# A change to a kernel

A Trainium2 kernel in raw Bass for eight cores. Each change is traced through the code before it is run; then its result is given, and at the end why.

## The inputs

From the reference program:

~~~python
D_MODEL = 1024
BATCH = 8
SEQ = 2048
DEPTH = 2
GRID_W = 64
CTX_LEN = 256
RET_HEADS = 4
RET_DIM = 64
RET_W = RET_HEADS * RET_DIM
RET_CHUNK = 128
MLA_HEADS = 8
MLA_NOPE = 64
MLA_ROPE = 32
MLA_V = 64
MLA_Q_RANK = 256
MLA_KV_RANK = 128
MLA_W = MLA_HEADS * MLA_V
POOL_GROUPS = 4
POOL_WINDOWS = (2, 4, 8, 16)
POOL_W = D_MODEL - RET_W - MLA_W
POOL_GDIM = POOL_W // POOL_GROUPS
MIX_W = RET_W + MLA_W + POOL_W
IN_SIZES = (RET_W, RET_W, RET_W, RET_W, MLA_Q_RANK, MLA_KV_RANK, MLA_ROPE, POOL_W)
IN_W = sum(IN_SIZES)
D_FF = 4 * D_MODEL
Q_BLOCK = 128
ROPE_BASE = 10000.0
EPS = 1e-6
def setup_inputs(seed: int = 0) -> dict:
    key = jax.random.key(seed)
    ks = jax.random.split(key, 20)
    f32 = jnp.float32
    def nrm(k, shape, fan_in):
        return jax.random.normal(k, shape, f32) * (fan_in ** -0.5)
    def gain(k, shape):
        return 1.0 + 0.02 * jax.random.normal(k, shape, f32)
    base = 1.0 - 2.0 ** (-5.0 - jnp.arange(RET_HEADS, dtype=f32))
    logit = jnp.log(base) - jnp.log1p(-base)
    ret_decay_logit = jnp.broadcast_to(logit, (DEPTH, 2, RET_HEADS)) + 0.1 * jax.random.normal(ks[12], (DEPTH, 2, RET_HEADS), f32)
    return {
        "x": jax.random.normal(ks[0], (BATCH, SEQ, D_MODEL), f32),
        "c": jax.random.normal(ks[1], (BATCH, D_MODEL), f32),
        "ctx": jax.random.normal(ks[2], (BATCH, CTX_LEN, D_MODEL), f32),
        "c_ctx": jax.random.normal(ks[3], (D_MODEL,), f32),
        "w_ada": nrm(ks[4], (DEPTH, D_MODEL, 6 * D_MODEL), D_MODEL),
        "b_ada": 0.01 * jax.random.normal(ks[5], (DEPTH, 6 * D_MODEL), f32),
        "norm_mix": gain(ks[6], (DEPTH, D_MODEL)),
        "w_in": nrm(ks[7], (DEPTH, D_MODEL, IN_W), D_MODEL),
        "q_norm": gain(ks[8], (DEPTH, MLA_Q_RANK)),
        "w_uq": nrm(ks[9], (DEPTH, MLA_Q_RANK, MLA_HEADS * (MLA_NOPE + MLA_ROPE)), MLA_Q_RANK),
        "kv_norm": gain(ks[10], (DEPTH, MLA_KV_RANK)),
        "w_ukv": nrm(ks[11], (DEPTH, MLA_KV_RANK, MLA_HEADS * (MLA_NOPE + MLA_V)), MLA_KV_RANK),
        "ret_decay_logit": ret_decay_logit,
        "w_pool": nrm(ks[13], (DEPTH, POOL_GROUPS, POOL_GDIM, POOL_GDIM), POOL_GDIM),
        "pool_scale": 1.0 + 0.1 * jax.random.normal(ks[14], (DEPTH, POOL_W), f32),
        "w_out": nrm(ks[15], (DEPTH, MIX_W, D_MODEL), MIX_W),
        "norm_mlp": gain(ks[16], (DEPTH, D_MODEL)),
        "w_ff1": nrm(ks[17], (DEPTH, D_MODEL, D_FF), D_MODEL),
        "w_ff2": nrm(ks[18], (DEPTH, D_FF, D_MODEL), D_FF),
        "norm_final": gain(ks[19], (D_MODEL,)),
    }
~~~

## The kernel

This version passes the check below. Parts that the changes do not touch are left out, as marked.

~~~python
import numpy as np
from contextlib import ExitStack
import concourse.bass as bass
import concourse.mybir as mybir
from concourse.bass_utils import run_bass_kernel_spmd
F32 = mybir.dt.float32
BF16 = mybir.dt.bfloat16
ALU = mybir.AluOpType
AF = mybir.ActivationFunctionType
AX = mybir.AxisListType
D = 1024
T = 2304
NT = 18
BLK = [(0, 256), (256, 512), (768, 512), (1280, 512), (1792, 512)]
EPS = 1e-6
SCALE_MLA = 96.0 ** -0.5
B_ORDER = [1, 0] + list(range(17, 1, -1))
# ... lines 18 to 21 left out
    def at(self, *key):
        return (self.sem, 0) if Sig.counting else (self.sem, self.n[key])
    def tick(self, *key):
        if Sig.counting:
            assert key not in self.n, key
            self.total += self.step
            self.n[key] = self.total
        else:
            self.told += self.step
            assert self.n[key] == self.told, (key, self.n[key], self.told)
        return self.sem, self.step
class Counting:
    def wait_ge(self, *a, **k):
        return self
# ... lines 36 to 55 left out
def qblocks(l):
    return [0, 1, 2, 3, 4] if l == 0 else [1, 2, 3, 4]
# ... lines 58 to 62 left out
    order = qorder(l)
# ... lines 64 to 69 left out
    for qi, bi in enumerate(order):
# ... lines 71 to 88 left out
def build_nc():
# ... lines 90 to 112 left out
    def bank(b, p0, p1, c0, c1):
        if b < 4:
            o = 512 * (b % 2)
            return ps2[b // 2][p0:p1, o + c0:o + c1]
        if b < 7:
            return ps1[b - 4][p0:p1, c0:c1]
        return psT32[p0:p1, c0:c1]
# ... lines 120 to 122 left out
    H = ar.alloc("H", [128, 8, T], BF16)
# ... lines 124 to 138 left out
    A12 = [ar.alloc("A1", [128, 2, 8, 2], F32), ar.alloc("A2", [128, 2, 8, 2], F32)]
    AF_ = ar.alloc("AFin", [128, 8], F32)
    lg = ar.alloc("lg", [128, 2, 2, 4], F32)
    lg2 = ar.alloc("lg2", [128, 2, 2, 2], F32)
    ones2 = ar.alloc("ones2", [128, 128], BF16)
    small = ar.alloc("small", [128, 64], F32)
    epsb = ar.alloc("epsb", [128, 4], F32)
    base = ar.off
    def own(name, shape, dt, off):
        return ar.alloc(name, shape, dt, off=base + off)
    WqA = own("WqA", [128, 8, 512], BF16, 0)
# ... lines 150 to 152 left out
    kr = own("kr", [128, 2, T], BF16, 16384)
    vbt = own("vbt", [128, NT, 256], BF16, 25600)
    Sbf = own("Sbf", [128, NT, 2, 2, 64], BF16, 34816)
    t1f = [own("t1f", [128, 512], F32, 44032 + 2048 * i) for i in range(2)]
    t2f = [own("t2f", [128, 512], F32, 48128 + 2048 * i) for i in range(2)]
# ... lines 158 to 160 left out
    Sf = [own("Sf", [128, 2, 64], F32, 52480 + 512 * i) for i in range(4)]
    Wv = own("Wv", [128, 8, 256], BF16, 54528)
    SD = [own("SD", [128, 2, 2, 2, 128], BF16, 54528 + 2048 * i) for i in range(2)]
    rope = [own("rope", [128, 2, 512], F32, 58624 + 4096 * i) for i in range(2)]
    kt = own("kt", [128, 4, 256], BF16, 66816)
    vw = [own("vw", [128, 512], BF16, 68864 + 1024 * i) for i in range(4)]
    mconst = own("mconst", [128, 4, 128], F32, 72960)
# ... lines 168 to 174 stand in the diff
    sqr = own("sqr", [128, 2, 512], BF16, 75008)
    gs = own("gs", [128, 2, 512], F32, 77056)
    l1 = own("l1", [128, 2, 512], F32, 81152)
# ... lines 178 to 184 stand in the diff
    Wu = own("Wu", [128, 8, 256], BF16, 0)
    Wout_p = own("Wout_p", [128, 2, 1024], BF16, 4096)
# ... lines 187 to 213 left out
    vaug = ar.alloc("vaug", [128, NT, 4, 192], BF16)
    qTh = [ar.alloc("qTh", [128, 512], BF16) for _ in range(QRING)]
    PT = [ar.alloc("PT", [128, 1024], BF16) for _ in range(3)]
    mixm = [ar.alloc("mixm", [128, 4, 512], BF16) for _ in range(2)]
# ... lines 218 to 224 stand in the diff
    wada1 = own("wada", [128, 8, 1024], BF16, 79872)
    ost = [own("ost", [128, 512], F32, 79872 + 2048 * i) for i in range(4)]
    stack = ExitStack()
    def sig(name, step=1):
        return Sig(stack.enter_context(nc.semaphore(name)), step)
    x_in = [sig("x_in%d" % b, 16) for b in range(5)]
    const_in = sig("const_in", 16)
    wada_in = [sig("wada_in%d" % i, 16) for i in range(2)]
    wk_in, wq_in, wg_in, woutr_in = sig("wk_in", 16), sig("wq_in", 16), sig("wg_in", 16), sig("woutr_in", 16)
# ... lines 234 to 236 left out
    ang_in = [sig("angles_in%d" % i, 16) for i in range(2)]
    wuq_in, wukv_in, woutm_in = sig("wuq_in", 16), sig("wukv_in", 16), sig("woutm_in", 16)
    w1_in = [sig("w1_in%d" % i, 16) for i in range(3)]
    w2_in = [sig("w2_in%d" % i, 16) for i in range(3)]
    out_done = [sig("out_done%d" % i, 16) for i in range(4)]
    consts_set = sig("consts_set")
# ... lines 243 to 249 stand in the diff
    pl_pe, pl_act, pl_dve = sig("pool_pe"), sig("pool_act"), sig("pool_dve")
    mp_pe, mp_act, mp_dve = sig("mlaproj_pe"), sig("mlaproj_act"), sig("mlaproj_dve")
    kv_pe, kv_act, kv_dve = sig("kv_pe"), sig("kv_act"), sig("kv_dve")
    s_done, p_done, pv_done, side_pe = sig("s_done"), sig("p_done"), sig("pv_done"), sig("side_pe")
    at_dve, ones_set = sig("att_dve"), sig("ones_set")
# ... lines 255 to 257 left out
    ost_done = sig("ost_done")
# ... lines 259 to 266 left out
    def mod(l, vi, c, w):
        return modT[:, l, vi * 8 + c, w:w + 1]
    def xblk(c, bi):
        t0, n = BLK[bi]
        return X[:, c, t0:t0 + n]
# ... lines 272 to 276 left out
        sp.dma_start(out=cst[:, :], in_=cst_d).then_inc(*const_in.tick())
# ... lines 278 to 281 left out
        sp.dma_start(out=Wvf[:, :, :], in_=w_in_d[l].rearrange("(k p) n -> p k n", p=128)[:, :, 512:768]
                     ).then_inc(*wvf_in.tick(l))
    def sp_x(sp, bi):
        t0, n = BLK[bi]
        sp.dma_start(out=X[:, :, t0:t0 + n], in_=xT_d.rearrange("(c p) t -> p c t", p=128)[:, :, t0:t0 + n]
                     ).then_inc(*x_in[bi].tick())
# ... lines 288 to 370 left out
    def tiles_of(bi):
        return [0, 1] if bi == 0 else list(range(4 * bi - 2, 4 * bi + 2))
    def outs(l):
        return [4, 3, 2, 1] + ([0] if l == 0 else [])
# ... lines 375 to 377 left out
    def pool_wk(pool, l):
        wv = w_in_d[l].rearrange("(k p) n -> p k n", p=128)
        if l:
            pool.wait_ge(*ada_mm.at(1, 5))
        pool.dma_start(out=WkA[:, :, 0:256], in_=wv[:, :, 256:512]).then_inc(*wk_in.tick(l, 0))
        pool.dma_start(out=WkA[:, :, 256:512], in_=wv[:, :, 1984:2240]).then_inc(*wk_in.tick(l, 1))
    def pool_wq(pool, l):
        wv = w_in_d[l].rearrange("(k p) n -> p k n", p=128)
        if l:
            pool.wait_ge(*ff2_done.at(0, 6, 4, 7))
        else:
            pool.wait_ge(*h_done.at(0, 0, 4, 7))
        pool.dma_start(out=WqA[:, :, 0:256], in_=wv[:, :, 0:256]).then_inc(*wq_in.tick(l, 0))
# ... lines 391 to 401 stand in the diff
        what, bi = RT_USES[i]
        if i == 2 or i == 3:
            sp.wait_ge(*k_dve.at(l, "t", i - 1, 1))
# ... lines 405 to 411 stand in the diff
        sp.dma_start(out=rope[r][:, :, :], in_=ropeR_d.rearrange("p (a t) -> p a t", a=2)[:, :, (bi - 1) * 512:bi * 512]
                     ).then_inc(*rope_in[r].tick(l, what, bi))
# ... lines 414 to 427 left out
        sp.dma_start(out=mconst[:, :, :], in_=mconst_d.rearrange("p (a i) -> p a i", a=4)).then_inc(*rtab_in.tick(l, 0))
        sp.dma_start(out=efree[:, :, :], in_=efree_d.rearrange("p (a i) -> p a i", a=2)).then_inc(*rtab_in.tick(l, 1))
# ... lines 430 to 477 left out
        ts = tiles_of(bi) if bi < 5 else []
        return [ts[0:2], ts[2:4]]
    def pe_states(pe, l):
# ... lines 481 to 520 left out
        for bi in range(5):
# ... lines 522 to 524 left out
                keys(bi + 1)
            if l == 0 and bi < 3:
# ... lines 527 to 533 stand in the diff
                for p in range(2):
# ... lines 535 to 540 stand in the diff
                if half == 0:
                    pe.wait_ge(*k_act.at(l, "kt", bi))
                sums(bi, half)
    def act_states(act, l):
        def values(bi, half):
            if pairs_of(bi)[half]:
                tb = pairs_of(bi)[half][1]
                act.wait_ge(*k_pe.at(l, "v", tb))
                act.activation(out=vbt[:, tb - 1:tb + 1, :],
                               in_=bank(4 + half, 0, 128, 0, 512).rearrange("p (a e) -> p a e", a=2),
                               func=AF.Copy).then_inc(*k_act.tick(l, "v", tb))
# ... lines 552 to 559 left out
        for bi in range(5):
# ... lines 561 to 572 left out
            for half in range(2):
                if bi < 4:
                    values(bi + 1, half)
                if pairs_of(bi)[half]:
# ... lines 577 to 579 left out
                    act.activation(out=Ust[:, tb - 1:tb + 1, :, :], in_=u5[:, :, :, 1, :],
                                   func=AF.Copy).then_inc(*k_act.tick(l, "ub", tb))
# ... lines 582 to 607 stand in the diff
            for p in range(2):
                dve.wait_ge(*k_pe.at(l, "k", bi, p))
                dve_rope(dve, k_dve, l, "k", bi, p, 2 * p, kr[:, p, t0:t0 + n], "kr")
        def values(bi, half):
            for j, tb in enumerate(pairs_of(bi)[half]):
                dve.wait_ge(*k_act.at(l, "v", tb + 1 - j))
# ... lines 614 to 616 left out
                dve.tensor_tensor(out=vw[tb % 4][:, :].rearrange("p (h d e) -> p h d e", h=4, d=2),
                                  in0=bc(pv, 2, [128, 4, 2, 64]), in1=bc(wk2[:, :, :], 3, [128, 4, 2, 64]),
                                  op=ALU.mult).then_inc(*k_dve.tick(l, "vw", tb))
# ... lines 620 to 627 left out
        for bi in range(5):
# ... lines 629 to 635 left out
            for half in range(2):
                for j, tb in enumerate(pairs_of(bi)[half]):
                    if j == 0:
                        dve.wait_ge(*k_act.at(l, "ub", tb + 1))
                    if tb >= 4:
                        dve.wait_ge(*sf_copied.at(l, tb - 4))
                    for p in range(2):
                        c0 = j * 256 + p * 128
                        u = bank(6, 0, 128, c0, c0 + 64)
                        if tb == 0:
                            dve.tensor_copy(out=Sf[0][:, p, :], in_=u).then_inc(*k_dve.tick(l, "sf", tb, p))
                            continue
                        dve.wait_ge(*k_dve.at(l, "sf", tb - 1, p))
                        dve.scalar_tensor_tensor(out=Sf[tb % 4][:, p, :], in0=Sf[(tb - 1) % 4][:, p, :],
                                                 scalar=G2[:, 0, p:p + 1], in1=u, op0=ALU.mult,
# ... lines 651 to 659 stand in the diff
                dve.scalar_tensor_tensor(out=Ust[:, tb, p, :], in0=Ust[:, s, p, :], scalar=G2[:, 1, p:p + 1],
                                         in1=Ust[:, tb, p, :], op0=ALU.mult,
# ... lines 662 to 708 stand in the diff
                        q0, c0 = (h % 2) * 64, (2 * c + h // 2) * 128
                        ins = pe.matmul(bank(sb[h % 2], 0, 128, c0, c0 + 128),
                                        kr[q0:q0 + 64, h // 2, tb * 128:(tb + 1) * 128],
# ... lines 712 to 741 stand in the diff
                    inter = [(d_, s) for d_, s in ((0, tb - 1 if tb else None), (1, slot_b(tb))) if s is not None]
                    for d_, s in inter:
                        ins = pe.matmul(bank(2 + p, q0, q0 + 64, c * 128, c * 128 + 128), Sbf[q0:q0 + 64, s, d_, p, :],
# ... lines 745 to 756 stand in the diff
    def pair(b, n):
        return ps2[b // 2][:, :].rearrange("p (a i) -> p a i", a=2)[:, :, 0:n]
    def act_outs(act, l):
        order = outs(l)
        def gate(i):
            bi = order[i]
            n = BLK[bi][1]
# ... lines 764 to 770 stand in the diff
        for i, bi in enumerate(order):
# ... lines 772 to 785 stand in the diff
        for i in range(4, len(upairs(l))):
# ... lines 787 to 806 stand in the diff
                                            in0=qr[i % 2][:, p, 0:nt * 128].rearrange("p (c i) -> p c i", c=nt),
                                            in1=bc(tabQ[:, d_, p, :], 1, [128, nt, 128]), op=ALU.mult)
            ins.then_inc(*o_dve.tick(l, "qb", bi))
        def gate(i):
            bi = order[i]
            n = BLK[bi][1]
            dve.wait_ge(*o_act.at(l, "l2", bi))
            dve.scalar_tensor_tensor(out=both(l2, n), in0=both(l2, n), scalar=0.5, in1=both(l1, n), op0=ALU.mult,
                                     op1=ALU.add).then_inc(*o_dve.tick(l, "cm", bi))
        def finish(i):
            bi = order[i]
            n = BLK[bi][1]
            dve.wait_ge(*o_act.at(l, "r", bi))
# ... lines 820 to 832 stand in the diff
                    dve.wait_ge(*o_pe.at(l, "o", order[i - 1]))
                for par in range(2):
                    dve.tensor_tensor(out=SD[g][:, par, :, :, :],
# ... lines 836 to 867 stand in the diff
                       ).then_inc(*woutp_in.tick(l))
        pool.wait_ge(*o_pe.at(l, "g", last))
# ... lines 870 to 874 left out
        tb = upairs(l)[i]
# ... lines 876 to 882 left out
    def act_u(act, l, i):
        tb = upairs(l)[i]
        act.wait_ge(*pl_pe.at(l, "u", i))
        act.activation(out=utok[:, tb:tb + 2, :], in_=bank(4 + i % 4, 0, 128, 0, 512).rearrange("p (a e) -> p a e", a=2),
                       func=AF.Copy).then_inc(*pl_act.tick(l, "u", i))
    def pe_pool(pe, l):
        order = qblocks(l)
        nu = len(upairs(l))
        def fold(half):
            for p in range(2):
                for par in range(2):
                    b = 2 * p + par
# ... lines 895 to 903 stand in the diff
        def pooled(i):
            bi = order[i]
            for p in range(2):
# ... lines 907 to 911 left out
                for j, tb in enumerate(tiles_of(bi)):
                    first, last = tb in (0, 2), tb in (1, NT - 1)
# ... lines 914 to 958 left out
        order = qblocks(l)
        for i, bi in enumerate(order):
# ... lines 961 to 971 left out
    def dve_pool(dve, l):
        for half in range(2):
            for p in range(2):
                for par in range(2):
                    b = 2 * p + par
                    dve.wait_ge(*pl_pe.at(l, "fold", half, b))
                    dve.tensor_copy(out=Wc[64 * par:64 * par + 64, p, half * 512:half * 512 + 512],
                                    in_=bank(b, 64 * par, 64 * par + 64, 0, 512)).then_inc(*pl_dve.tick(l, "fold", half, b))
# ... lines 980 to 982 left out
        for bi in qblocks(l):
# ... lines 984 to 986 left out
        if l == 0:
# ... lines 988 to 994 stand in the diff
                       ).then_inc(*wm2_in.tick(l))
    ANGLES = [("p", bi) for bi in range(1, 5)] + [("q", bi) for bi in range(1, 5)]
    def sp_angles(sp, l, what, bi):
        i = ANGLES.index((what, bi))
        if i >= 2:
            was, b0 = ANGLES[i - 2]
            sp.wait_ge(*(mp_dve.at(l, b0, "r2") if was == "p" else at_dve.at(l, "r1", b0, 1)))
        sp.dma_start(out=rq[i % 2][:, :, :], in_=ropeM_d.rearrange("p (a t) -> p a t", a=2)[:, :, (bi - 1) * 512:bi * 512]
                     ).then_inc(*ang_in[i % 2].tick(l, what, bi))
# ... lines 1004 to 1007 left out
        for bi in range(1, 5):
# ... lines 1009 to 1012 left out
        for bi in range(5):
# ... lines 1014 to 1048 left out
        for bi in range(5):
# ... lines 1050 to 1068 left out
        for bi in range(5):
# ... lines 1070 to 1115 left out
        old = qorder(l)[i // 8]
# ... lines 1117 to 1122 left out
        for bi in qorder(l):
# ... lines 1124 to 1145 left out
        for i, (what, j, bi) in enumerate(KV):
# ... lines 1147 to 1158 left out
        for i, (what, j, bi) in enumerate(KV):
# ... lines 1160 to 1171 left out
        for i, (what, j, bi) in enumerate(KV):
# ... lines 1173 to 1199 left out
        order = qorder(l)
# ... lines 1201 to 1292 left out
    def dve_att(dve, l):
        dve_kv(dve, l)
        order = qorder(l)
# ... lines 1296 to 1298 left out
        for st in att_steps(l):
# ... lines 1300 to 1322 left out
            elif st[0] == "qn":
                bi, j = st[1:]
                n = BLK[bi][1]
                b, _ = side.take("qn", bi, j)
# ... lines 1327 to 1332 left out
            elif st[0] == "fin":
# ... lines 1334 to 1338 left out
                dve.reciprocal(out=rden[o0:o0 + 64, 0:n],
                               in_=bank(4 + h % 2, d0, d0 + 64, 0, n)).then_inc(*at_dve.tick(l, "rden", bi, h))
                dve.wait_ge(*at_dve.at(l, "rden", bi, h))
                if qi >= 2 and h == 0:
                    dve.wait_ge(*side_pe.at(l, "w", order[qi - 2], 7))
                dve.tensor_tensor(out=mixm[qi % 2][o0:o0 + 64, h // 2, 0:n], in0=bank(4 + h % 2, o0, o0 + 64, 0, n),
                                  in1=rden[o0:o0 + 64, 0:n], op=ALU.mult).then_inc(*at_dve.tick(l, "mix", bi, h))
            elif st[0] == "w":
                bi, oc = st[1:]
                if bi != order[-1]:
                    b, _ = side.take("x", bi, oc)
# ... lines 1350 to 1355 stand in the diff
    def mlp_jobs(l):
        return [(g, bi) for g in range(8) for bi in qblocks(l)]
# ... lines 1358 to 1360 left out
    def norm_prev(key, back=1):
        i = norm_seq().index(key)
        return norm_seq()[i - back] if i >= back else None
    def ahead(l, k):
        return (l, 1, qblocks(l)[k]) if k < len(qblocks(l)) else None
# ... lines 1366 to 1368 left out
    def pool_mlp(pool, l):
        last = qorder(l)[-1]
        for g in range(8):
            s = g % 3
            if g == 0:
# ... lines 1374 to 1379 stand in the diff
            pool.dma_start(out=W1[s][:, :, :],
                           in_=w_ff1_d[l].rearrange("(k p) n -> p k n", p=128)[:, :, g * 512:(g + 1) * 512]
                           ).then_inc(*w1_in[s].tick(l, g))
            pool.dma_start(out=W2[s][:, :, :],
                           in_=w_ff2_d[l, g * 512:(g + 1) * 512, :].rearrange("(k p) n -> p k n", p=128)
# ... lines 1385 to 1390 stand in the diff
        for k in range(len(jobs) + 1):
            if k < len(jobs):
# ... lines 1393 to 1400 left out
    def norm_bufs(key):
        i = norm_seq().index(key) % 2
        if key[:2] == (0, 0):
            return n_sq, n_rs[i], n_tf, 7
        return m_sq, m_rs[i], m_tf, 0 if key in (ahead(0, 0), ahead(1, 0)) else 7
    def pe_norm_block(pe, key):
        n = BLK[key[2]][1]
        sq, _, _, b = norm_bufs(key)
# ... lines 1409 to 1414 left out
    def act_norm_squares(act, key):
        l, p, bi = key
        t0, n = BLK[bi]
        if norm_prev(key):
            act.wait_ge(*ss_done.at(*norm_prev(key)))
        if p == 1:
            act.wait_ge(*at_dve.at(l, "x", bi, 7))
# ... lines 1422 to 1425 left out
        act.activation(out=norm_bufs(key)[0][:, :, 0:n], in_=X[:, :, t0:t0 + n], func=AF.Square).then_inc(*sq_done.tick(*key))
    def act_norm_root(act, key):
        l, p, bi = key
        n = BLK[bi][1]
# ... lines 1430 to 1450 stand in the diff
        _, rs, tf, _ = norm_bufs(key)
        dve.wait_ge(*rs_done.at(*key))
# ... lines 1453 to 1459 stand in the diff
                    dve.wait_ge(*out_done[c % 4].at(*was))
# ... lines 1461 to 1473 stand in the diff
        u = 0
        last = qorder(l)[-1]
        for k in range(len(jobs) + 2):
            if k < len(jobs):
# ... lines 1478 to 1483 left out
                if g == 0:
                    pe.wait_ge(*h_done.at(l, 1, bi, 7))
# ... lines 1486 to 1569 left out
    def sp_final(sp):
        bs = qblocks(1)
# ... lines 1572 to 1578 stand in the diff
            sp.wait_ge(*out_done[i].at(bs[-1], 4 + i))
    def pe_program(pe):
# ... lines 1581 to 1618 left out
    def pool_program(pool):
# ... lines 1620 to 1623 left out
        for l in range(2):
# ... lines 1625 to 1635 left out
                pool_ada(pool, 0, 5)
# ... lines 1637 to 1645 stand in the diff
            sp_ret(sp, l)
# ... lines 1647 to 1755 left out
~~~

## The check

Each version is built for the chip and then run in the instruction-level simulator with its race detector on. The run must end, and the outputs must be finite and agree with the reference within bounds. A version can fail by a data race, a semaphore race, a deadlock, NaN or inf, wrong values, a read of memory that it has not written, or a refusal by the build. The simulator fills memory that was never written with NaN and refuses most reads of bytes that still belong to an earlier tile.

## Change 1, to the kernel above

~~~diff
--- before.py
+++ after.py
@@ -168,7 +168,7 @@
     efree = own("efree", [128, 2, 128], F32, 75008)
     mtmp = own("mtmp", [128, 2, 128], F32, 76032)
     WkA = own("WkA", [128, 8, 512], BF16, 79872)
-    Ust = own("Ust", [128, NT, 2, 64], F32, 88064)
+    Ust = own("Ust", [128, NT, 2, 64], F32, 89344)
     Wvf = own("Wvf", [128, 8, 256], F32, 88064)
     qr = [own("qr", [128, 2, 512], BF16, 66816 + 2048 * i) for i in range(2)]
     qd = [own("qd", [128, 2, 512], BF16, 70912 + 2048 * i) for i in range(2)]
@@ -178,7 +178,7 @@
     l2 = own("l2", [128, 2, 512], F32, 85248)
     mixr = own("mixr", [128, 2, T], BF16, 89344)
     n_sq = own("sq", [128, 8, 512], BF16, 0)
-    n_tf = [own("tmpf", [128, 512], F32, 8192 + 2048 * i) for i in range(2)]
+    n_tf = [own("tmpf", [128, 512], F32, 8192 + 2048 * i) for i in range(3)]
     n_rs = [own("rs", [128, 512], F32, (77056, 14336)[i]) for i in range(2)]
     wada0 = [own("wada", [128, 8, 1024], BF16, 16384 + 16384 * i) for i in range(2)]
     wadaP = own("wada", [128, 8, 1024], BF16, 67584)
@@ -218,7 +218,7 @@
     W1 = [own("W1", [128, 8, 512], BF16, (0, 34816, 51200)[i]) for i in range(3)]
     W2 = [own("W2", [128, 4, 1024], BF16, (8192, 43008, 59392)[i]) for i in range(3)]
     m_sq = own("sq", [128, 8, 512], BF16, 18432)
-    m_tf = [own("tmpf", [128, 512], F32, 26624 + 2048 * i) for i in range(2)]
+    m_tf = [own("tmpf", [128, 512], F32, (26624, 28672, 16384)[i]) for i in range(3)]
     m_rs = [own("rs", [128, 512], F32, 30720 + 2048 * i) for i in range(2)]
     rl = [own("rl", [128, 512], F32, 67584 + 2048 * i) for i in range(2)]
     h1 = [own("h1", [128, 4, 512], BF16, 71680 + 4096 * i) for i in range(2)]
@@ -243,7 +243,7 @@
     small_act, small_dve = sig("small_act"), sig("small_dve")
     ada_mm, mod_set, a_set = sig("ada_mm"), sig("mod_set"), sig("a_set")
     sq_done, ss_done, ln_done, rs_done = sig("sq_done"), sig("ss_done"), sig("ln_done"), sig("rs_done")
-    tf_done, h_done = sig("tf_done"), sig("h_done")
+    tf_done, h_done = {0: sig("tf_done_dve"), 1: sig("tf_done_pool")}, sig("h_done")
     rt_act, rt_dve = sig("rettab_act"), sig("rettab_dve")
     k_pe, k_act, k_dve, sf_copied = sig("states_pe"), sig("states_act"), sig("states_dve"), sig("states_copied")
     o_pe, o_act, o_dve = sig("retout_pe"), sig("retout_act"), sig("retout_dve")
@@ -391,11 +391,17 @@
         pool.dma_start(out=WqA[:, :, 256:512], in_=wv[:, :, 1728:1984]).then_inc(*wq_in.tick(l, 1))
         pool.dma_start(out=Wg[:, :, :], in_=wv[:, :, 768:1024]).then_inc(*wg_in.tick(l))
     def pool_ret(pool, l):
-        for tb in range(NT):
-            if tb == 6 and l == 0:
+        if l == 0:
+            pool_norm_block(pool, (0, 0, 0))
+            pool_norm_block(pool, (0, 0, 1))
+        for bi in range(5):
+            if l == 0 and bi < 3:
+                pool_norm_block(pool, (0, 0, bi + 2))
+            for tb in tiles_of(bi):
+                pool.wait_ge(*k_dve.at(l, "sf", tb, 1))
+                pool.tensor_copy(out=Sbf[:, tb, 0, :, :], in_=Sf[tb % 4][:, :, :]).then_inc(*sf_copied.tick(l, tb))
+            if l == 0 and bi == 2:
                 pool_wq(pool, l)
-            pool.wait_ge(*k_dve.at(l, "sf", tb, 1))
-            pool.tensor_copy(out=Sbf[:, tb, 0, :, :], in_=Sf[tb % 4][:, :, :]).then_inc(*sf_copied.tick(l, tb))
     RT_USES = [("k", 1), ("k", 2), ("k", 3), ("k", 4), ("q", 2), ("q", 1)]
     RT_BUF = [0, 1, 0, 1, 1, 0]
     def sp_rope(sp, l, i):
@@ -405,7 +411,7 @@
         elif i == 4:
             sp.wait_ge(*o_dve.at(l, "t", 4, 1))
         elif i == 5:
-            sp.wait_ge(*o_dve.at(l, "t", 3, 1))
+            sp.wait_ge(*o_dve.at(l, "t", 3, 0))
         elif l:
             sp.wait_ge(*ff2_done.at(0, 5, 4, 7))
         r = RT_BUF[i]
@@ -527,7 +533,7 @@
                 pe.wait_ge(*ln_done.at(0, 0, bi + 2))
             elif l and bi == 0:
                 pe.wait_ge(*ln_done.at(1, 0, 4))
-            pe.wait_ge(*(k_dve.at(l, "kr", bi) if bi else k_dve.at(l, "t", 0, 1)))
+            pe.wait_ge(*(k_dve.at(l, "kr", bi, 1) if bi else k_dve.at(l, "t", 0, 1)))
             if bi:
                 pe.wait_ge(*k_act.at(l, "kt", bi - 1))
             for j, tb in enumerate(tiles_of(bi)):
@@ -535,6 +541,9 @@
                     ins = pe.transpose(psT[:, j * 256 + p * 128:j * 256 + p * 128 + 128],
                                        kr[:, p, tb * 128:(tb + 1) * 128], ident[:, :])
             ins.then_inc(*k_pe.tick(l, "tr", bi))
+            if bi == 4:
+                pe.wait_ge(*wq_in.at(l, 1))
+                pe_queries(pe, l, 0, 0)
             for half in range(2):
                 if bi < 4:
                     values(bi + 1, half)
@@ -582,26 +591,26 @@
                 if l == 0 and bi < 2 and half == 0:
                     act_norm_squares(act, (0, 0, bi + 3))
         act_ret_decays(act, l)
-        for bi in (0, 4, 3, 2, 1):
-            ts = tiles_of(bi)
-            act.wait_ge(*k_dve.at(l, "sb", ts[0], 1))
-            act.activation(out=Sbf[:, ts[0]:ts[-1] + 1, 1, :, :], in_=Ust[:, ts[0]:ts[-1] + 1, :, :],
-                           func=AF.Copy).then_inc(*k_act.tick(l, "sb", bi))
+        act_back(act, l, 0)
+        act_back(act, l, 4)
+    def act_back(act, l, bi):
+        ts = tiles_of(bi)
+        act.wait_ge(*k_dve.at(l, "sb", ts[0], 1))
+        act.activation(out=Sbf[:, ts[0]:ts[-1] + 1, 1, :, :], in_=Ust[:, ts[0]:ts[-1] + 1, :, :],
+                       func=AF.Copy).then_inc(*k_act.tick(l, "sb", bi))
     def dve_rope(dve, sg, l, what, bi, p, ba, out, key):
         n = BLK[bi][1]
         if bi == 0:
             dve.tensor_copy(out=out, in_=bank(ba, 0, 128, 0, n)).then_inc(*sg.tick(l, "t", bi, p))
         else:
             tab, there = rope_tab(l, what, bi)
-            if p == 0:
-                dve.wait_ge(*there)
+            dve.wait_ge(*there)
             dve.tensor_tensor(out=t1f[p][:, :], in0=bank(ba, 0, 128, 0, n), in1=tab[:, 0, :], op=ALU.mult)
             dve.tensor_tensor(out=t2f[p][:, :], in0=bank(ba + 1, 0, 128, 0, n), in1=tab[:, 1, :],
                               op=ALU.mult).then_inc(*sg.tick(l, "t", bi, p))
             dve.wait_ge(*sg.at(l, "t", bi, p))
-            ins = dve.tensor_tensor(out=out, in0=t1f[p][:, :], in1=t2f[p][:, :], op=ALU.add)
-            if p == 1:
-                ins.then_inc(*sg.tick(l, key, bi))
+            dve.tensor_tensor(out=out, in0=t1f[p][:, :], in1=t2f[p][:, :],
+                              op=ALU.add).then_inc(*sg.tick(l, key, bi, p))
     def dve_states(dve, l):
         def keys(bi):
             t0, n = BLK[bi]
@@ -651,9 +660,11 @@
                                                  op1=ALU.add).then_inc(*k_dve.tick(l, "sf", tb, p))
                 if bi < 4:
                     values(bi + 1, half)
-    def dve_scan_back(dve, l):
-        for tb in B_ORDER[1:]:
+    def dve_scan_back(dve, l, bi):
+        for tb in reversed(tiles_of(bi)):
             s = slot_b(tb)
+            if s is None:
+                continue
             for p in range(2):
                 if s != B_ORDER[0]:
                     dve.wait_ge(*k_dve.at(l, "sb", s, p))
@@ -662,47 +673,43 @@
                                          op1=ALU.add).then_inc(*k_dve.tick(l, "sb", tb, p))
     QB = ((0, 1), (6, 7))
     SB0, SB1 = (4, 5), (2, 3)
+    def pe_queries(pe, l, i, p):
+        bi = outs(l)[i]
+        t0, n = BLK[bi]
+        if i == 0 and p == 0:
+            pe.wait_ge(*k_dve.at(l, "t", 4, 0))
+        elif i == 0:
+            pe.wait_ge(*k_dve.at(l, "sf", NT - 1, 1))
+            pe.wait_ge(*k_act.at(l, "kt", 4))
+        elif p == 0:
+            pe.wait_ge(*o_dve.at(l, "gs", outs(l)[i - 1]))
+        else:
+            pe.wait_ge(*o_dve.at(l, "t", outs(l)[i - 1], 1))
+        for s in range(2 if bi else 1):
+            for k in range(8):
+                ins = pe.matmul(bank(QB[p][s], 0, 128, 0, n), WqA[:, k, s * 256 + p * 128:s * 256 + p * 128 + 128],
+                                H[:, k, t0:t0 + n], start=k == 0, stop=k == 7)
+        ins.then_inc(*o_pe.tick(l, "q", bi, p))
     def pe_outs(pe, l):
         order = outs(l)
-        free = {b: k_act.at(l, "kt", 4) for b in (7,)}
-        free[6] = k_dve.at(l, "sf", NT - 1, 1)
-        for b in (0, 1):
-            free[b] = k_dve.at(l, "t", 4, 0)
-        for b in (2, 3):
-            free[b] = k_dve.at(l, "t", 4, 1)
-        for b in (4, 5):
-            free[b] = k_dve.at(l, "vw", NT - 1)
-        def queries(i):
+        def squares(i):
             bi = order[i]
-            t0, n = BLK[bi]
-            for p in range(2):
-                for s in range(2 if bi else 1):
-                    b = QB[p][s]
-                    pe.wait_ge(*free[b])
-                    free[b] = o_dve.at(l, "t", bi, p)
-                    for k in range(8):
-                        ins = pe.matmul(bank(b, 0, 128, 0, n), WqA[:, k, s * 256 + p * 128:s * 256 + p * 128 + 128],
-                                        H[:, k, t0:t0 + n], start=k == 0, stop=k == 7)
-                ins.then_inc(*o_pe.tick(l, "q", bi, p))
-        def squares(bi):
             n = BLK[bi][1]
             pe.wait_ge(*o_act.at(l, "sq", bi))
+            pe.wait_ge(*o_dve.at(l, "o", bi))
             for p in range(2):
-                pe.wait_ge(*free[p])
-                free[p] = o_act.at(l, "l2", bi)
-                ins = pe.matmul(bank(p, 0, 128, 0, n), ones2[:, :], sqr[:, p, 0:n], start=True, stop=True)
+                ins = pe.matmul(bank(2 + p, 0, 128, 0, n), ones2[:, :], sqr[:, p, 0:n], start=True, stop=True)
             ins.then_inc(*o_pe.tick(l, "ss", bi))
-        pe.wait_ge(*wq_in.at(l, 1))
-        pe.wait_ge(*wg_in.at(l))
-        queries(0)
-        for i, bi in enumerate(order):
-            t0, n = BLK[bi]
-            pe.wait_ge(*o_dve.at(l, "qr" if bi else "t", bi, *(() if bi else (1,))))
+        def scores(i):
+            bi = order[i]
+            for p in range(2):
+                pe.wait_ge(*(o_dve.at(l, "qr", bi, p) if bi else o_dve.at(l, "t", bi, p)))
             for g in range(len(tiles_of(bi)) // 2):
                 sb = (SB0, SB1)[g]
-                for par in range(2):
-                    pe.wait_ge(*free[sb[par]])
-                    free[sb[par]] = o_dve.at(l, "SD", bi, g, par)
+                if g == 0:
+                    pe.wait_ge(*(o_dve.at(l, "SD", order[i - 1], 0, 1) if i else k_dve.at(l, "vw", NT - 1)))
+                else:
+                    pe.wait_ge(*(o_act.at(l, "l2", order[i - 1]) if i else k_dve.at(l, "t", 4, 1)))
                 for c in range(2):
                     tb = tiles_of(bi)[2 * g + c]
                     for h in range(4):
@@ -712,30 +719,28 @@
                                         qr[i % 2][q0:q0 + 64, h // 2, (2 * g + c) * 128:(2 * g + c + 1) * 128],
                                         start=True, stop=True)
                 ins.then_inc(*o_pe.tick(l, "s", bi, g))
-            if i:
-                squares(order[i - 1])
+        def gate(i):
+            bi = order[i]
+            t0, n = BLK[bi]
+            pe.wait_ge(*o_dve.at(l, "t", bi, 0))
             for p in range(2):
-                pe.wait_ge(*free[p])
-                free[p] = o_dve.at(l, "gs", bi)
                 for k in range(8):
                     ins = pe.matmul(bank(p, 0, 128, 0, n), Wg[:, k, p * 128:(p + 1) * 128], H[:, k, t0:t0 + n],
                                     start=k == 0, stop=k == 7)
             ins.then_inc(*o_pe.tick(l, "g", bi))
-            if i + 1 < len(order):
-                queries(i + 1)
-            pe.wait_ge(*o_dve.at(l, "qb", bi))
-            pe.wait_ge(*k_act.at(l, "sb", 1))
-            pe.wait_ge(*sf_copied.at(l, NT - 1))
-            for b in (2, 3):
-                pe.wait_ge(*free[b])
-                free[b] = o_dve.at(l, "o", bi)
+        def products(i):
+            bi = order[i]
+            pe.wait_ge(*o_dve.at(l, "SD", bi, len(tiles_of(bi)) // 2 - 1, 1))
+            if i:
+                pe.wait_ge(*o_act.at(l, "l2", order[i - 1]))
             for c, tb in enumerate(tiles_of(bi)):
-                if c % 2 == 0:
-                    pe.wait_ge(*o_dve.at(l, "SD", bi, c // 2, 1))
                 for h in range(4):
                     q0, p = (h % 2) * 64, h // 2
                     pe.matmul(bank(2 + p, q0, q0 + 64, c * 128, c * 128 + 128), vbt[:, tb, h * 64:(h + 1) * 64],
                               SD[c // 2][:, h % 2, c % 2, p, :], start=c == 0, stop=False)
+            pe.wait_ge(*o_dve.at(l, "qb", bi))
+            pe.wait_ge(*k_act.at(l, "sb", bi))
+            pe.wait_ge(*sf_copied.at(l, NT - 1))
             for c, tb in enumerate(tiles_of(bi)):
                 for h in range(4):
                     q0, p = (h % 2) * 64, h // 2
@@ -745,12 +750,26 @@
                                         qd[d_][q0:q0 + 64, p, c * 128:(c + 1) * 128],
                                         start=False, stop=d_ == inter[-1][0] and tb == tiles_of(bi)[-1])
             ins.then_inc(*o_pe.tick(l, "o", bi))
+        pe_queries(pe, l, 0, 1)
+        pe.wait_ge(*wg_in.at(l))
+        for i in range(len(order)):
+            if i:
+                squares(i - 1)
+            if i + 1 < len(order):
+                pe_queries(pe, l, i + 1, 1)
+            scores(i)
+            gate(i)
+            products(i)
+            if i + 1 < len(order):
+                pe_queries(pe, l, i + 1, 0)
         pe.wait_ge(*wu_in.at(l))
         for i in range(len(upairs(l))):
             if i == 4:
-                squares(order[-1])
-            if i < 4:
-                pe.wait_ge(*free[4 + i])
+                squares(len(order) - 1)
+            if i in (0, 1):
+                pe.wait_ge(*o_dve.at(l, "SD", order[-1], 0, i))
+            elif i in (2, 3):
+                pe.wait_ge(*o_dve.at(l, "t", order[-1], 1))
             pe_u(pe, l, i)
     def both(t, n):
         return t[:, :, 0:n]
@@ -764,7 +783,7 @@
             act.wait_ge(*o_pe.at(l, "ss", bi))
             if i:
                 act.wait_ge(*o_dve.at(l, "y", order[i - 1]))
-            act.activation(out=both(l2, n), in_=pair(0, n), func=AF.Ln, bias=epsb[:, 1:2],
+            act.activation(out=both(l2, n), in_=pair(2, n), func=AF.Ln, bias=epsb[:, 1:2],
                            scale=1.0 / 64.0).then_inc(*o_act.tick(l, "l2", bi))
             act.wait_ge(*o_dve.at(l, "cm", bi))
             act.activation(out=both(l2, n), in_=both(l2, n), func=AF.Exp, scale=-1.0).then_inc(*o_act.tick(l, "r", bi))
@@ -772,14 +791,19 @@
             n = BLK[bi][1]
             if i:
                 gate(i - 1)
+            if i == 1:
+                act_back(act, l, 2)
+                act_back(act, l, 1)
+            act.wait_ge(*o_pe.at(l, "o", bi))
+            if i:
+                act.wait_ge(*o_pe.at(l, "ss", order[i - 1]))
+            act.activation(out=both(sqr, n), in_=pair(2, n), func=AF.Square).then_inc(*o_act.tick(l, "sq", bi))
             act.wait_ge(*o_dve.at(l, "gs", bi))
             act.activation(out=both(l1, n), in_=both(gs, n), func=AF.Exp, scale=-1.0).then_inc(*o_act.tick(l, "e", bi))
             act.wait_ge(*o_act.at(l, "e", bi))
             act.activation(out=both(l1, n), in_=both(l1, n), func=AF.Ln, bias=epsb[:, 2:3]).then_inc(*o_act.tick(l, "l1", bi))
-            act.wait_ge(*o_pe.at(l, "o", bi))
-            if i:
-                act.wait_ge(*o_pe.at(l, "ss", order[i - 1]))
-            act.activation(out=both(sqr, n), in_=pair(2, n), func=AF.Square).then_inc(*o_act.tick(l, "sq", bi))
+            if i == 0:
+                act_back(act, l, 3)
         for i in range(4):
             act_u(act, l, i)
         gate(len(order) - 1)
@@ -787,20 +811,20 @@
             act_u(act, l, i)
     def dve_outs(dve, l):
         order = outs(l)
-        def queries(i):
+        def queries(i, p):
             bi = order[i]
             n = BLK[bi][1]
-            for p in range(2):
-                dve.wait_ge(*o_pe.at(l, "q", bi, p))
-                if i >= 2 and p == 0:
-                    dve.wait_ge(*o_pe.at(l, "s", order[i - 2], len(tiles_of(order[i - 2])) // 2 - 1))
-                dve_rope(dve, o_dve, l, "q", bi, p, QB[p][0], qr[i % 2][:, p, 0:n], "qr")
+            dve.wait_ge(*o_pe.at(l, "q", bi, p))
+            if i >= 2:
+                dve.wait_ge(*o_pe.at(l, "s", order[i - 2], len(tiles_of(order[i - 2])) // 2 - 1))
+            dve_rope(dve, o_dve, l, "q", bi, p, QB[p][0], qr[i % 2][:, p, 0:n], "qr")
         def decays(i):
             bi = order[i]
             nt = len(tiles_of(bi))
             if i:
                 dve.wait_ge(*o_pe.at(l, "o", order[i - 1]))
-            dve.wait_ge(*(o_dve.at(l, "qr", bi) if bi else o_dve.at(l, "t", bi, 1)))
+            for p in range(2):
+                dve.wait_ge(*(o_dve.at(l, "qr", bi, p) if bi else o_dve.at(l, "t", bi, p)))
             for d_ in range(2):
                 for p in range(2):
                     ins = dve.tensor_tensor(out=qd[d_][:, p, 0:nt * 128].rearrange("p (c i) -> p c i", c=nt),
@@ -820,13 +844,17 @@
             t0 = BLK[bi][0]
             dve.tensor_tensor(out=mixr[:, :, t0:t0 + n], in0=both(gs, n), in1=both(l2, n),
                               op=ALU.mult).then_inc(*o_dve.tick(l, "y", bi))
-        queries(0)
+        queries(0, 0)
+        dve.wait_ge(*k_act.at(l, "ub", NT - 1))
+        dve_scan_back(dve, l, 0)
+        dve_scan_back(dve, l, 4)
+        queries(0, 1)
         dve.wait_ge(*rt_act.at(l, "tq"))
-        decays(0)
-        dve_scan_back(dve, l)
-        dve.wait_ge(*k_act.at(l, "sb", 1))
         for i, bi in enumerate(order):
             n = BLK[bi][1]
+            if i:
+                queries(i, 0)
+                gate(i - 1)
             for g in range(len(tiles_of(bi)) // 2):
                 dve.wait_ge(*o_pe.at(l, "s", bi, g))
                 if g == 0 and i:
@@ -836,32 +864,32 @@
                                       in0=bank((SB0, SB1)[g][par], 0, 128, 0, 512).rearrange("p (c q i) -> p c q i", c=2, q=2),
                                       in1=bc(Mtab[:, par, :, :], 1, [128, 2, 2, 128]),
                                       op=ALU.mult).then_inc(*o_dve.tick(l, "SD", bi, g, par))
-            if i:
-                gate(i - 1)
+            decays(i)
+            for back in ((3,), (2, 1))[i] if i < 2 else ():
+                dve_scan_back(dve, l, back)
+            if i == 1:
+                dve.wait_ge(*k_act.at(l, "sb", 1))
             if i:
                 finish(i - 1)
+                dve.wait_ge(*o_dve.at(l, "y", order[i - 1]))
             dve.wait_ge(*o_pe.at(l, "g", bi))
-            if i:
-                dve.wait_ge(*o_dve.at(l, "y", order[i - 1]))
             dve.tensor_scalar(out=both(gs, n), in0=pair(0, n), scalar1=-40.0, scalar2=None,
                               op0=ALU.max).then_inc(*o_dve.tick(l, "gs", bi))
             if i + 1 < len(order):
-                queries(i + 1)
+                queries(i + 1, 1)
             dve.wait_ge(*o_act.at(l, "sq", bi))
             dve.wait_ge(*o_act.at(l, "e", bi))
             dve.wait_ge(*o_dve.at(l, "gs", bi))
             dve.tensor_tensor(out=both(gs, n), in0=pair(2, n), in1=both(gs, n), op=ALU.mult).then_inc(*o_dve.tick(l, "o", bi))
-            if i + 1 < len(order):
-                decays(i + 1)
         dve_wps(dve, l)
         gate(len(order) - 1)
         finish(len(order) - 1)
     def pool_pool(pool, l):
         last = outs(l)[-1]
-        pool.wait_ge(*o_dve.at(l, "t", 1, 1))
+        pool.wait_ge(*o_dve.at(l, "t", 1, 0))
         pool.dma_start(out=bands[:, :, :], in_=bands_d.rearrange("p (a i) -> p a i", a=20)).then_inc(*bands_in.tick(l))
         pool.dma_start(out=WplT[:, :, :], in_=w_pool_d[l].rearrange("p (a c) -> p a c", a=2)).then_inc(*wpl_in.tick(l))
-        pool.wait_ge(*o_pe.at(l, "q", last, 1))
+        pool.wait_ge(*o_pe.at(l, "q", last, 0))
         pool.dma_start(out=Wu[:, :, :], in_=w_in_d[l].rearrange("(k p) n -> p k n", p=128)[:, :, 1440:1696]
                        ).then_inc(*wu_in.tick(l))
         pool.dma_start(out=Wout_p[:, :, :], in_=w_out_d[l, 768:1024, :].rearrange("(k p) n -> p k n", p=128)
@@ -895,9 +923,9 @@
                     if half:
                         pe.wait_ge(*pl_dve.at(l, "fold", 0, b))
                     elif b >= 2:
-                        pe.wait_ge(*o_dve.at(l, "o", outs(l)[-1]))
+                        pe.wait_ge(*o_act.at(l, "l2", outs(l)[-1]))
                     else:
-                        pe.wait_ge(*o_act.at(l, "l2", outs(l)[-1]))
+                        pe.wait_ge(*o_dve.at(l, "gs", outs(l)[-1]))
                     pe.matmul(bank(b, 64 * par, 64 * par + 64, 0, 512), Wps[64 * par:64 * par + 64, p, :],
                               Wout_p[64 * par:64 * par + 64, p, half * 512:half * 512 + 512], start=True,
                               stop=True).then_inc(*pl_pe.tick(l, "fold", half, b))
@@ -988,7 +1016,7 @@
             dve_ada(dve, 0, 3)
     def pool_mproj(pool, l):
         pool.wait_ge(*o_pe.at(l, "o", outs(l)[-1]))
-        pool.wait_ge(*o_dve.at(l, "qr", 1))
+        pool.wait_ge(*o_dve.at(l, "qr", 1, 0))
         pool.dma_start(out=Wm1[:, :, :], in_=w_in_d[l].rearrange("(k p) n -> p k n", p=128)[:, :, 1024:1440]
                        ).then_inc(*wm1_in.tick(l))
         pool.dma_start(out=Wm2[:, :, :], in_=w_in_d[l].rearrange("(k p) n -> p k n", p=128)[:, :, 1632:1728]
@@ -1350,6 +1378,7 @@
                 else:
                     b = LAST_W[oc]
                     if oc == 0:
+                        dve.wait_ge(*at_dve.at(l, "mix", bi, 7))
                         dve_norm_block(dve, ahead(l, 0))
                 dve.wait_ge(*side_pe.at(l, "w", bi, oc))
                 xupdate(dve, l, 2, oc, bi, b).then_inc(*at_dve.tick(l, "x", bi, oc))
@@ -1374,6 +1403,7 @@
                 pool.wait_ge(*side_pe.at(l, "qn", last, 3))
                 pool.wait_ge(*kpe_in.at(l, 7))
             elif g == 1:
+                pool_norm_block(pool, ahead(l, 0))
                 pool.wait_ge(*side_pe.at(l, "w", last, 7))
             elif g >= 3:
                 pool.wait_ge(*ff2_done.at(l, g - 3, 4, 7))
@@ -1385,6 +1415,14 @@
                            ).then_inc(*w2_in[s].tick(l, g))
             if l == 0 and g >= 2:
                 pool_ada(pool, 1, g - 2)
+            if g == 2:
+                for k in range(1, len(qblocks(l))):
+                    pool_norm_block(pool, ahead(l, k))
+        if l == 0:
+            pool_wk(pool, 1)
+            pool_wq(pool, 1)
+        for bi in qblocks(l):
+            pool_norm_block(pool, (l + 1, 0, bi))
     def mlp_uses(l):
         out = []
         jobs = mlp_jobs(l)
@@ -1430,21 +1468,31 @@
         _, rs, _, b = norm_bufs(key)
         act.wait_ge(*ss_done.at(*key))
         old = norm_prev(key, 2)
-        if old:
-            act.wait_ge(*(tf_done.at(*old, 7) if old[0] < 2 else ost_done.at(old[2], 7)))
+        for c in (6, 7) if old else ():
+            act.wait_ge(*(ost_done.at(old[2], c) if (old[0], c) == (2, 6) else tf_done[c % 2].at(*old, c)))
         act.activation(out=rs[:, 0:n], in_=bank(b, 0, 128, 0, n), func=AF.Ln, bias=epsb[:, 0:1]).then_inc(*ln_done.tick(*key))
         act.wait_ge(*ln_done.at(*key))
         act.activation(out=rs[:, 0:n], in_=rs[:, 0:n], func=AF.Exp, scale=-0.5).then_inc(*rs_done.tick(*key))
     def act_norm_shift(act, key):
         l, p, bi = key
         t0, n = BLK[bi]
+        tf, w = norm_bufs(key)[2], int(bi == 0)
         if l == 2:
+            for c in range(1, 8, 2):
+                was = (bi, c - 4) if c >= 4 else (bi - 1, c + 4) if bi > 1 else None
+                if was:
+                    act.wait_ge(*out_done[c % 4].at(*was))
+                act.wait_ge(*tf_done[1].at(*key, c))
+                act.activation(out=ost[c % 4][:, 0:n], in_=tf[c % 3][:, 0:n], func=AF.Copy,
+                               scale=AF_[:, c:c + 1]).then_inc(*h_done.tick(*key, c))
             return
         act.wait_ge(*mod_set.at(l, 3 * p))
+        act.wait_ge(*a_set.at(l, p, 1))
         for c in range(8):
-            act.wait_ge(*tf_done.at(*key, c))
-            act.activation(out=H[:, c, t0:t0 + n], in_=norm_bufs(key)[2][c % 2][:, 0:n], func=AF.Identity,
-                           bias=mod(l, 3 * p, c, int(bi == 0))).then_inc(*h_done.tick(*key, c))
+            act.wait_ge(*tf_done[c % 2].at(*key, c))
+            act.activation(out=H[:, c, t0:t0 + n], in_=tf[c % 3][:, 0:n], func=AF.Identity,
+                           scale=A12[p][:, l, c, w:w + 1] if c % 2 else 1.0,
+                           bias=mod(l, 3 * p, c, w)).then_inc(*h_done.tick(*key, c))
     def dve_norm_block(dve, key):
         l, p, bi = key
         n = BLK[bi][1]
@@ -1453,7 +1501,7 @@
         if l < 2:
             dve.wait_ge(*a_set.at(l, p, 1))
         old = norm_prev(key)
-        for c in range(8):
+        for c in range(0, 8, 2):
             if l == 2:
                 was = (bi, c - 4) if c >= 4 else (old[2], c + 4) if old[0] == 2 else None
                 if was:
@@ -1461,13 +1509,33 @@
                 dve.scalar_tensor_tensor(out=ost[c % 4][:, 0:n], in0=xblk(c, bi), scalar=AF_[:, c:c + 1], in1=rs[:, 0:n],
                                          op0=ALU.mult, op1=ALU.mult).then_inc(*ost_done.tick(bi, c))
                 continue
-            if c >= 2:
-                dve.wait_ge(*h_done.at(*key, c - 2))
+            if c >= 3:
+                dve.wait_ge(*h_done.at(*key, c - 3))
             elif old:
-                dve.wait_ge(*h_done.at(*old, c + 6))
-            dve.scalar_tensor_tensor(out=tf[c % 2][:, 0:n], in0=xblk(c, bi),
+                dve.wait_ge(*h_done.at(*old, (6, 7, 5)[c]))
+            dve.scalar_tensor_tensor(out=tf[c % 3][:, 0:n], in0=xblk(c, bi),
                                      scalar=A12[p][:, l, c, int(bi == 0):int(bi == 0) + 1], in1=rs[:, 0:n],
-                                     op0=ALU.mult, op1=ALU.mult).then_inc(*tf_done.tick(*key, c))
+                                     op0=ALU.mult, op1=ALU.mult).then_inc(*tf_done[0].tick(*key, c))
+    def pool_norm_block(pool, key):
+        l, p, bi = key
+        n = BLK[bi][1]
+        _, rs, tf, _ = norm_bufs(key)
+        pool.wait_ge(*rs_done.at(*key))
+        old = norm_prev(key)
+        for c in range(1, 8, 2):
+            if l == 2:
+                if c >= 7:
+                    pool.wait_ge(*h_done.at(*key, c - 6))
+                elif old[0] == 2 and c == 1:
+                    pool.wait_ge(*h_done.at(*old, 7))
+                elif old[0] == 2:
+                    pool.wait_ge(*h_done.at(*old, {3: 3, 5: 5}[c]))
+            elif c >= 3:
+                pool.wait_ge(*h_done.at(*key, c - 3))
+            elif old:
+                pool.wait_ge(*h_done.at(*old, (6, 7, 5)[c]))
+            pool.tensor_tensor(out=tf[c % 3][:, 0:n], in0=xblk(c, bi), in1=rs[:, 0:n],
+                               op=ALU.mult).then_inc(*tf_done[1].tick(*key, c))
     def pe_mlp(pe, l):
         jobs = mlp_jobs(l)
         uses = mlp_uses(l)
@@ -1572,7 +1640,7 @@
         for bi in bs:
             t0, n = BLK[bi]
             for c in range(8):
-                sp.wait_ge(*ost_done.at(bi, c))
+                sp.wait_ge(*(h_done.at(2, 0, bi, c) if c % 2 else ost_done.at(bi, c)))
                 sp.dma_start(out=outT_d[c * 128:(c + 1) * 128, t0 - 256:t0 - 256 + n],
                              in_=ost[c % 4][:, 0:n]).then_inc(*out_done[c % 4].tick(bi, c))
         for i in range(4):
@@ -1637,9 +1705,6 @@
             stage_over(pool, "pool", l, "proj")
             pool_ones(pool, l)
             pool_mlp(pool, l)
-            if l == 0:
-                pool_wk(pool, 1)
-                pool_wq(pool, 1)
     def sp_program(sp):
         sp_setup(sp)
         for l in range(2):
~~~

### Trace

1. Inventory, in diff order.
 - `Ust` moves from 88064 to 89344. `n_tf` gains a third buffer at 12288, and `m_tf` a third at 16384.
 - `tf_done` splits into a DVE and a Pool semaphore.
 - `pool_ret` gains norm blocks. `sp_rope` i=5 waits on `t,3,0`.
 - PE issues the first queries inside `pe_states`. The backward scan and `act_back` go block by block.
 - `kr`/`qr` ticks become per p. `pe_outs` is rewritten: squares in banks 2,3, and p=1 queries before p=0.
 - ACT and DVE outs are reordered. Wu, bands, Wm and fold waits are renamed.
 - `dve_att` gains a wait on `mix`. `pool_mlp` gains norm blocks, and `pool_wk`/`pool_wq` move in.
 - The norm splits: even c on DVE, odd c on Pool, with ACT applying the A scale. The final output does likewise, and `sp_final` waits on `h_done` for odd c.

2. `Ust` is 18·2·64·4 = 9216 bytes, so 89344 to 98560, exactly `mixr`. `l2` is 85248 to 89344 and no longer overlaps `Ust`, which matters because the scan now runs during outs. Can `finish(0)` write `mixr` over live `Ust`? At i=1 DVE runs `dve_scan_back` for blocks 2 and 1, then `dve.wait_ge(*k_act.at(l, "sb", 1))`, then `finish(0)`. ACT ticks `sb` in order 0,4,3,2,1, so that wait covers every `Ust` read.

3. Backward scan data. Block 0: tb=1 is skipped (`s is None`), and tb=0 reads slot 1. Block 4: tb=17 reads slot 0, then 16 to 14 follow. Block 3 starts from slot 14. `products(0)` (block 4) needs slots 0 and 15 to 17; `sb,4` follows `sb,0` on ACT. `products(1)` (block 3) needs `sb,3`, issued by ACT at the end of i=0. Both come early enough.

4. Banks in outs. `pe_queries(0,0)` waits `t,4,0` for banks 0,1; `(0,1)` waits `sf,17` for bank 6 and `kt,4` for bank 7. `gate(i)` waits `t,bi,0`; the next p=0 queries wait `gs`; the next p=1 queries wait `t,bi,1`. Banks 2,3 go scores g=1 → SD → products → `sq` and `o` → squares → `l2` → next scores g=1, each hop having a printed wait. Block 0 has one score group, and its `products` waits the previous `l2`. No bank conflict appears.

5. Deadlock in outs? For i=1, DVE `queries(1,0)` needs PE after `gs` of i=0, already issued. `gate(0)` needs `l2`, from squares(0), from `o` of i=0. PE `scores(1)` needs `qr` for p=1 (end of DVE i=0) and p=0 (start of i=1). ACT runs `gate(0)`, `act_back` 2 and 1, then waits `o_pe o`, which needs SD and `qb`; DVE issues both before waiting on `sb,1`. The last trip is the same without next queries. No cycle.

6. Overlays at the early queries. `qr[0]` at 66816 is `kt`. DVE writes it after its `sf,17`, which waited on `ub,17`, so the sums that read `kt` have ended. `rope[0]` is reloaded after `t,3,0`; since p=1 now runs first, p=0 is the last reader. Wu waits `q,last,0`, again the last query.

7. Norm ring of three. c → tf: 0,1,2,0,1,2,0,1. c≥3 waits `h_done` c−3; c=0,1,2 wait the previous block's 6,7,5. Both engines agree. `act_norm_root` reuses `rs` after c=6 and c=7, each on its own semaphore. Final block: odd c use tf 1,0,2,1; c=7 waits c=1; the next block waits 7,3,5. `ost` reuse waits `out_done[c % 4]` on both writers. These keys are all ticked.

8. New operands: Pool `tensor_tensor` reads and writes SBUF only, which the Trainium skill's GPSIMD page permits. ACT takes a per-partition scale, also legal. `n_tf[2]` at 12288 may share bytes with a retention buffer, whose placement is left out.

9. `m_tf[2]` occupies 16384 to 18432. Who else uses these bytes? `kr = own("kr", [128, 2, T], BF16, 16384)`: its p=0 row runs 16384 to 20992. `norm_bufs` gives m buffers to every key outside (0,0), so (1,0,4) uses `m_tf[2]` for c=2 and c=5. Block 0's `kr` columns 0 to 255 are bytes 16384 to 16896, the start of that buffer.

10. Is layer 1's first `kr` write ordered after ACT has read c=5 of (1,0,4)? The write is `dve.tensor_copy(out=out, in_=bank(ba, ...))` in `dve_rope`, in the printed lines behind only `dve.wait_ge(*k_pe.at(l, "k", bi, p))`. DVE's last norm step is c=6, which waits on `h_done` c=3. Pool's c=5 write waits on `h_done` c=2, and ACT reads c=5 after `tf_done[1]`. Neither event is awaited by DVE in printed lines.

11. Can PE close it? Key matmuls for block 0 need block 0's H. At bi=0 of layer 1, PE later waits `ln_done.at(1, 0, 4)` before its transposes. That wait would be needless had PE already waited for all of H, so the keys are seemingly not gated on block 4's `h_done`. The start of `pe_states` is left out, so this is strong evidence only.

12. Did older overlays have this problem? `m_sq` also lies under `kr`, but DVE waits `rs_done` in `dve_norm_block`, which ACT ticks after PE's `ss_done`, so the chain through PE and ACT orders DVE. Old `m_tf` lies under `vbt`, which ACT writes after its own reads and behind `act.wait_ge(*k_pe.at(l, "v", tb))`. The new buffer is different: ACT reads it, Pool writes it, and DVE overwrites it. As the skill's overview says, engines order themselves only by semaphores. A wait on an ACT result in the left-out head of `dve_states` would close it; none is visible.

13. `pool_mlp` order: `pool_norm_block(ahead(l, 0))` precedes the wait on `w,last,7`, and its `rs` comes from the norm sum at the start of the last `w` steps, so Pool blocks nothing. Norms 1 to 4 precede load g=3, which needs job g=0 anyway. (1,0,bi) follow `pool_wq`, which waits only on g=6. The added `mix` wait guards DVE's own reads at the attention end, not `kr`.

14. The outs rewrite holds. The one open access is the layer 1 `kr` copy over `m_tf[2]` while ACT may read, or Pool write, c=5 of (1,0,4). The race detector would be expected to report it, unless an unseen wait orders it. Forecast: a data race, with real doubt from the omitted lines.

Verdict before the run: it fails with a data race (chance of passing: 45 in 100).

### Result

The version passed the check.

## Why change 1 passed

A near version failed with a data race:

~~~text
RaceCondition: Single-core race (core 0)
READ(rope_38_80) without proper synchronization with prior op WRITE(rope_38_80) that updates rope_in1 to 48, but this READ only waited on rope_in1 >= 32. The prior op is SDMA packets on HWDGE queue of SP (qSPDynamicHW) engines 0,1,2,3,4,5,6,7,8,9,10,11,12,13,14,15 (#13 on engine 0).
Prior Instruction I-23774 :  SP DMACopy out=[dt.float32@rope_38_80_set:[[1024, 128], [512, 2], [1, 512]]] in=[dt.float32@ropeR_set+512:[[2048, 256], [1, 1], [1, 512]]] queue=qSPDynamicHW mode=Copy oob_is_err=True cce_op=AluOpType.bypass single_packet=False ant_dge_precooked=False  update:S[rope_in1]+=16
[cut]
~~~

From that version to this one:

~~~diff
--- before.py
+++ after.py
@@ -169,5 +169,5 @@
     mtmp = own("mtmp", [128, 2, 128], F32, 76032)
     WkA = own("WkA", [128, 8, 512], BF16, 79872)
-    Ust = own("Ust", [128, NT, 2, 64], F32, 88064)
+    Ust = own("Ust", [128, NT, 2, 64], F32, 89344)
     Wvf = own("Wvf", [128, 8, 256], F32, 88064)
     qr = [own("qr", [128, 2, 512], BF16, 66816 + 2048 * i) for i in range(2)]
@@ -410,5 +410,5 @@
             sp.wait_ge(*k_dve.at(l, "t", i - 1, 1))
         elif i == 4:
-            sp.wait_ge(*o_dve.at(l, "t", 4, 0))
+            sp.wait_ge(*o_dve.at(l, "t", 4, 1))
         elif i == 5:
             sp.wait_ge(*o_dve.at(l, "t", 3, 0))
@@ -792,4 +792,7 @@
             if i:
                 gate(i - 1)
+            if i == 1:
+                act_back(act, l, 2)
+                act_back(act, l, 1)
             act.wait_ge(*o_pe.at(l, "o", bi))
             if i:
@@ -800,6 +803,6 @@
             act.wait_ge(*o_act.at(l, "e", bi))
             act.activation(out=both(l1, n), in_=both(l1, n), func=AF.Ln, bias=epsb[:, 2:3]).then_inc(*o_act.tick(l, "l1", bi))
-            if i + 1 < len(order) and order[i + 1]:
-                act_back(act, l, order[i + 1])
+            if i == 0:
+                act_back(act, l, 3)
         for i in range(4):
             act_u(act, l, i)
@@ -863,6 +866,8 @@
                                       op=ALU.mult).then_inc(*o_dve.tick(l, "SD", bi, g, par))
             decays(i)
-            if i + 1 < len(order) and order[i + 1]:
-                dve_scan_back(dve, l, order[i + 1])
+            for back in ((3,), (2, 1))[i] if i < 2 else ():
+                dve_scan_back(dve, l, back)
+            if i == 1:
+                dve.wait_ge(*k_act.at(l, "sb", 1))
             if i:
                 finish(i - 1)
~~~

The riskiest place is the reload of `rope[1]` for ("q", 2). `RT_BUF` puts ("k", 2), ("k", 4) and ("q", 2) in that buffer, so layer 0 gives `rope_in1` 16, 32 and 48. Block 4's queries reuse the ("k", 4) table. They run as `queries(0, 0)`, the scans of blocks 0 and 4, then `queries(0, 1)`, so p=1 reads last. The load must wait `o_dve.at(l, "t", 4, 1)`, and this version does. Block 3 is the reverse: `queries(i + 1, 1)` precedes `queries(i, 0)`, hence `t, 3, 0`.

The near version waits `t, 4, 0`. In the message, `ropeR_set+512` is block 2, hence the ("q", 2) load raising `rope_in1` to 48. The reader waited only on 32 and is likely block 4's p=1 on DVE. The rule, from the code and the message: a reload waits for the old contents' last reader.

The near version also kept `Ust` at 88064, over the last 1280 bytes of `l2`, and left block 1's backward scan and copy until i=2, after `gate(0)` writes `l2` (not run as a separate fault). Here `Ust` lies over `mixr`, and the wait on `sb, 1` precedes `finish(0)`.

On a chip. No chip run of this version is shown, and a pass in the simulator leaves that open.

The trace in hindsight. Steps 10 to 12 led step 14 to a false forecast: "Neither event is awaited by DVE in printed lines" became a forecast of a race. Step 11 took `pe.wait_ge(*ln_done.at(1, 0, 4))` as strong evidence that the keys ignore block 4's H. That wait is there for the norm's PSUM read before the transposes; it shows nothing about DVE's own waits. The 512-byte overlap of `m_tf[2]` and block 0's columns of `kr` is counted correctly, but step 12 itself named a wait that would close it. By the result something orders the pair; the printed lines do not show what.

Step 6 checked only `t,3,0` and its reason, "since p=1 now runs first", does not hold for block 4. The neighbouring `o_dve.at(l, "t", 4, 1)` was never visited. Reading `queries(0, 0)` and `queries(0, 1)` in `dve_outs` would have shown the opposite order and why the two waits differ. Step 2 rightly closed the move of `Ust`.

To carry over. When a change splits or reorders the halves of a table's readers, find the last reader for each block separately, first trip included, and check that the reload waits on that one.
